# A change to a kernel

A Trainium2 kernel in raw Bass. Each change is traced through the code before it is run; then its result is given, and at the end why.

## The inputs

From the reference program:

~~~python
D_MODEL = 1024
BATCH = 1
SEQ = 256
DEPTH = 1
N_META = 16
BLOCK = 128
WINDOW = 128
ATTN_PAD = BLOCK - N_META
ATTN_WIDTH = D_MODEL // 2
HEAD_DIM = 64
N_Q_HEADS = ATTN_WIDTH // HEAD_DIM
N_KV_HEADS = 2
GQA = N_Q_HEADS // N_KV_HEADS
KV_WIDTH = N_KV_HEADS * HEAD_DIM
SSM_WIDTH = D_MODEL - ATTN_WIDTH
SSM_CH = 16
SSM_GROUPS = SSM_WIDTH // SSM_CH
SSM_STATE = 64
DT_MIN = 0.001
DT_MAX = 0.1
IN_WIDTH = ATTN_WIDTH + 2 * KV_WIDTH + SSM_WIDTH
PEER_HEADS = 8
PEER_N_KEYS = 128
PEER_EXPERTS = PEER_N_KEYS * PEER_N_KEYS
PEER_TOPK = 16
PEER_DK = 256
PEER_HALF = PEER_DK // 2
PEER_CHUNK = 256
NORM_EPS = 1e-6
MASK_VALUE = -1e30
DEPTH_2 = 2
A_HEADS = D_MODEL // (2 * HEAD_DIM)
B_HEADS = D_MODEL // (4 * HEAD_DIM)
C_HEADS = D_MODEL // (2 * HEAD_DIM)
D_HEADS = D_MODEL // (2 * HEAD_DIM)
D_KV_HEADS = D_HEADS // 4
A_W = A_HEADS * HEAD_DIM
B_W = B_HEADS * 2 * HEAD_DIM
C_W = C_HEADS * HEAD_DIM
D_W = D_HEADS * HEAD_DIM
D_KV_W = D_KV_HEADS * HEAD_DIM
MOBA_TOPK = 3
def setup_inputs(seed=0):
    out = dict(first_inputs(seed))
    for name, value in second_inputs(seed + 1).items():
        if name != "x":
            out[name + "_2"] = value
    return out
def setup_inputs(seed=0):
    import zlib
    import numpy as np
    out = dict(_drawn_inputs(seed))
    spreads = {}
    factors = {'q_norm_g': 3.518,
     'k_norm_g': 3.047,
     'attn_sinks': 38.056,
     'ssm_a_re': 8.0,
     'ssm_glu_b': 5.324,
     'attn_out_g': 3.241,
     'ssm_out_g': 3.164,
     'norm2_g': 3.062,
     'qkn_e_2': 6.618,
     'lam_e_2': 3.998,
     'subln_e_2': 4.211,
     'ln_o_2': 3.708,
     'qkn_o_2': 8.0,
     'phi_pe_2': 7.138}
    for name, (base, spread) in spreads.items():
        noise = np.random.default_rng([zlib.crc32(name.encode()), seed]).standard_normal(out[name].shape)
        drawn = base * np.exp(spread * noise) if base else spread * noise
        out[name] = jnp.asarray(drawn.astype(out[name].dtype))
    for name, factor in factors.items():
        out[name] = (out[name] * factor).astype(out[name].dtype)
    return out
~~~

## The kernel

This version passes the check below. Parts that the changes do not touch are left out, as marked.

~~~python
from contextlib import ExitStack
import numpy as np
import concourse.bass as bass
from concourse import mybir
ALU = mybir.AluOpType
ACT = mybir.ActivationFunctionType
AX = mybir.AxisListType
F32 = mybir.dt.float32
U32 = mybir.dt.uint32
P = 128
D = 1024
KT = D // P
# ... lines 13 to 29 left out
NKEY = 128
# ... lines 31 to 37 left out
for _name, _w in (("norm1", KT), ("mix", KT), ("ln_e", KT), ("ln_o", KT), ("norm2", KT), ("qn", 1), ("kn", 1),
# ... lines 39 to 61 left out
class Weights:
    def __init__(self, nc, core, ring, dram):
# ... lines 64 to 66 left out
        self.next = 0
        self.done_with = {}
    def free(self, i, sem, value):
        self.done_with[i] = (sem, value)
    def pump(self, sync):
        while self.next < len(LOADS) and (self.next < RING or self.next - RING in self.done_with):
            i = self.next
            m, c, n = LOADS[i]
            if i >= RING:
                sync.wait_ge(*self.done_with[i - RING])
            src = self.dram[m].rearrange("(k p) n -> p k n", p=P)
            sync.dma_start(self.ring[:, i % RING, 0:src.shape[1], 0:n],
                           src[:, :, c:c + n]).then_inc(self.loaded[i % RING], 16)
            self.next += 1
    def wait(self, pe, i):
        pe.wait_ge(self.loaded[i % RING], 16 * (i // RING + 1))
    def at(self, i, k, a, b):
        return self.ring[:, i % RING, k, a:b]
class Signal:
    def __init__(self, sem):
        self.sem, self.total = sem, 0
class Span:
    def __init__(self, signal):
        self.of, self.base = signal, signal.total
    def add(self, n=1):
        self.of.total += n
        return self.of.sem, n
    def at(self, n):
        return self.of.sem, self.base + n
class Chain:
    def __init__(self, eng, sem):
        self.eng, self.sem, self.n = eng, sem, 0
    def step(self, ins):
        self.mark(ins)
        self.wait()
    def mark(self, ins):
        self.n += 1
        ins.then_inc(*self.sem.add())
    def wait(self, behind=0):
        if self.n > behind:
            self.eng.wait_ge(*self.sem.at(self.n - behind))
def bc(ap, n):
    return ap.unsqueeze(2).to_broadcast([ap.shape[0], ap.shape[1], n])
def bm(ap, n):
    return ap.unsqueeze(1).to_broadcast([ap.shape[0], n, ap.shape[1]])
class Room:
    def __init__(self, nc, at, end):
        self.nc, self.start, self.at, self.end = nc, at, at, end
    def sb(self, name, shape, dt=F32):
        size = -(-int(np.prod(shape[1:])) * 4 // 32) * 32
        assert self.at + size <= self.end, (name, self.at + size - self.end)
        a = self.nc.alloc_sbuf_tensor_at(name, shape, dt, offset=self.at)
        self.at += size
        return a
class Tensors:
    def __init__(self, nc, core):
        self.nc, self.core, self.signals = nc, core, {}
        self.pe, self.dve, self.act, self.pool, self.sp = nc.tensor, nc.vector, nc.scalar, nc.gpsimd, nc.sync
    def sem(self, name):
        if name not in self.signals:
            self.signals[name] = Signal(self.core.enter_context(self.nc.semaphore(name)))
        return Span(self.signals[name])
    def col(self, name):
        return self.cols[:, slice(*COLS[name])]
    def row(self, name):
        return self.rows[:, slice(*ROWS[name])]
class Stage:
    def __init__(self, t, name):
        self.t, self.name = t, name
    def sb(self, name, shape, dt=F32):
        return self.t.room.sb(f"{self.name}_{name}", shape, dt)
    def sem(self, name):
        return self.t.sem(name)
    def __enter__(self):
        self.mark = self.t.room.at
        return self
    def __exit__(self, *a):
        self.t.room.at = self.mark
def steps(*programs):
    live = list(programs)
# ... lines 147 to 152 stand in the diff
        owed += per
        while owed >= 1.0:
            next(other, None)
            owed -= 1.0
        yield
def one_by_one(*stages):
    for stage in stages:
        yield from stage()
def paced(*stages):
    for stage, rate in stages:
        lane, owed, live = stage(), 0.0, True
        while live:
            owed += rate
            while owed >= 1.0 and live:
                owed -= 1.0
                live = next(lane, lane) is not lane
            yield
def run(lane):
# ... lines 171 to 177 stand in the diff
    banks = ((t.PS[0], t.PS[1]), (t.PS[3], t.PS[4]), (t.PS[2],))[T]
    per = KT // len(banks)
    def act():
        t.act.wait_ge(t.constants, 32)
        t.act.wait_ge(t.tokens[T], 16)
        t.ach.step(t.act.activation(xn, x, ACT.Square, accum_out=t.ssq[0:rows, T:T + 1]))
        t.act.activation(t.root[0:rows, T:T + 1], t.ssq[0:rows, T:T + 1], ACT.Sqrt, bias=t.col("eps")[0:rows],
                         scale=1.0 / D).then_inc(*rooted.add())
        yield
        t.act.wait_ge(*normed.at(1))
        t.act.activation(xn, x, ACT.Copy, scale=t.rstd[0:rows, T:T + 1]).then_inc(*normed.add())
        yield
    def pe():
        yield
        t.pe.wait_ge(*normed.at(2))
        for h, bank in enumerate(banks):
            for k in range(per):
                ins = t.pe.transpose(bank[:, k * rows:(k + 1) * rows], xn[:, (per * h + k) * P:(per * h + k + 1) * P],
                                     t.ident[0:rows, 0:rows])
            ins.then_inc(*turned.add())
        yield
    def dve():
        t.dve.wait_ge(*rooted.at(1))
        t.dve.reciprocal(t.rstd[0:rows, T:T + 1], t.root[0:rows, T:T + 1]).then_inc(*normed.add())
        yield
        yield
        for h, bank in enumerate(banks):
            t.dve.wait_ge(*turned.at(h + 1))
            t.dve.tensor_tensor(t.XT[:, per * h:per * h + per, c0:c0 + rows],
                                bank[:, 0:per * rows].rearrange("p (k m) -> p k m", k=per),
                                bc(t.col("norm1")[:, per * h:per * h + per], rows), ALU.mult).then_inc(*placed.add())
        t.placed1[T] = placed.at(len(banks))
        yield
    return steps(act(), dve(), pe())
def project_u(t):
    summed, copied = t.sem("u_summed"), t.sem("u_copied")
    banks = (t.PS[5], t.PS[0], t.PS[1], t.PS[2])
    t.u_ready = copied
    def pe():
        for T in range(3):
            t.pe.wait_ge(*t.placed1[T])
        t.w.wait(t.pe, 0)
        for a in range(4):
            for k in range(KT):
                ins = t.pe.matmul(banks[a][:, 0:TOK], t.w.at(0, k, a * P, (a + 1) * P), t.XT[:, k, :], start=k == 0,
                                  stop=k == KT - 1)
                if k == KT // 2 - 1:
                    yield
            ins.then_inc(*summed.add())
            if a == 3:
                t.w.free(0, *summed.at(4))
            yield
    def act():
        for a in range(4):
            yield
            t.act.wait_ge(*summed.at(a + 1))
            t.act.activation(t.uT[:, a, :], banks[a][:, 0:TOK], ACT.Copy).then_inc(*copied.add())
            yield
    return steps(pe(), act())
def project_qkv(t, T):
    summed, copied = t.sem("qkv_summed"), t.sem("qkv_copied")
    c0 = META + T * P
    qb = t.PS[3] if T == 0 else t.PS[1]
    def pe():
        t.w.wait(t.pe, 1)
        t.pe.wait_ge(*t.u_ready.at(4))
        if T == 1:
            t.pe.wait_ge(*t.qkv_ready[0])
        for k in range(KT):
            ins = t.pe.matmul(t.PS[0][:, 0:256], t.XT[:, k, c0:c0 + P], t.w.at(1, k, 0, 256), start=k == 0,
                              stop=k == KT - 1)
            if k == KT // 2 - 1:
                yield
        ins.then_inc(*summed.add())
        if T == 0:
            yield
            for k in range(KT):
                ins = t.pe.matmul(t.PS[1][0:META, 0:256], t.XT[:, k, 0:META], t.w.at(1, k, 0, 256), start=k == 0,
                                  stop=k == KT - 1)
                if k == KT // 2 - 1:
# ... lines 258 to 281 left out
        for _ in range(4):
# ... lines 283 to 288 left out
    return steps(pe(), act())
def head_norm1(t, T):
    squared, rooted, normed, turned, placed = (
        t.sem(x) for x in ("h_squared", "h_rooted", "h_normed", "h_turned", "h_placed"))
    hd = lambda a: a.rearrange("p (h d) -> p h d", d=DH)
    n = 2 if T == 0 else 1
    def act():
# ... lines 296 to 301 left out
        t.act.wait_ge(*normed.at(1))
        t.act.activation(t.hrt[:, 0:10], t.hss[:, 0:10], ACT.Sqrt, bias=t.col("eps"),
                         scale=1.0 / DH).then_inc(*rooted.add())
        if T == 0:
            t.act.wait_ge(*normed.at(2))
            t.act.activation(t.hrt[0:META, 10:12], t.hss[0:META, 10:12], ACT.Sqrt, bias=t.col("eps")[0:META],
                             scale=1.0 / DH).then_inc(*rooted.add())
        yield
    def dve():
        yield
        t.dve.wait_ge(*squared.at(1))
        t.dve.tensor_reduce(t.hss[:, 0:10], hd(t.hsq[:, :]), AX.X, ALU.add).then_inc(*normed.add())
        if T == 0:
            t.dve.wait_ge(*squared.at(2))
            t.dve.tensor_reduce(t.hss[0:META, 10:12], hd(t.hsqm[:, :]), AX.X, ALU.add).then_inc(*normed.add())
        yield
        t.dve.wait_ge(*rooted.at(n))
# ... lines 319 to 322 left out
        t.dve.tensor_tensor(hd(t.qx[:, :]), hd(t.qn[:, T, :]), bc(t.hrs[:, 0:8], DH), ALU.mult).then_inc(*normed.add())
        for x in range(2):
            ins = t.dve.tensor_tensor(t.kx[:, :, x, :], hd(t.kv[:, T, 0:P]), bc(t.hrs[:, 8:10], DH), ALU.mult)
        ins.then_inc(*normed.add())
        if T == 0:
            for x in range(2):
                ins = t.dve.tensor_tensor(t.kxm[:, :, x, :], hd(t.kvm[:, 0:P]), bc(t.hrs[0:META, 10:12], DH), ALU.mult)
            ins.then_inc(*normed.add())
# ... lines 331 to 344 left out
    def pe():
# ... lines 346 to 349 left out
        t.pe.wait_ge(*normed.at(n + 1))
# ... lines 351 to 355 left out
        t.pe.wait_ge(*normed.at(n + 2))
        for g in range(2):
            ins = t.pe.transpose(t.PS[3][:, g * P:(g + 1) * P], t.kx[:, g].rearrange("p x d -> p (x d)"), t.ident[:, :])
        if T == 0:
            t.pe.wait_ge(*normed.at(n + 3))
# ... lines 361 to 365 left out
    return steps(act(), dve(), pe())
def attention1(t, T):
    scored, least, expd, sunk, turned, placed, mixed, written = (
        t.sem(x) for x in ("a_scored", "a_least", "a_expd", "a_sunk", "a_turned", "a_placed", "a_mixed", "a_written"))
# ... lines 370 to 465 left out
    return steps(pe(), dve(), act())
def mix_attention(t, T):
    rooted, turned, placed, summed, added = (
        t.sem(x) for x in ("m_rooted", "m_turned", "m_placed", "m_summed", "m_added"))
    f = load_of("w_out", T)
    banks = (t.PS[3], t.PS[2])
    def pe():
        t.pe.wait_ge(*t.attn_ready[T])
        t.pe.wait_ge(*t.heads_ready[1])
        for a in range(4):
            ins = t.pe.transpose(t.PS[2][:, a * P:(a + 1) * P], t.attn[T][:, a * P:(a + 1) * P], t.ident[:, :])
        ins.then_inc(*turned.add())
        yield
        yield
        for c in range(2):
            t.pe.wait_ge(*placed.at(1))
            t.w.wait(t.pe, f + c)
            for k in range(4):
                ins = t.pe.matmul(banks[c][:, :], t.mT[:, k, :], t.w.at(f + c, k, 0, 512), start=k == 0, stop=k == 3)
            ins.then_inc(*summed.add())
            yield
    def act():
        t.act.wait_ge(*t.attn_ready[T])
        t.ach.step(t.act.activation(t.zs[:, :, :].rearrange("p a m -> p (a m)"), t.attn[T][:, :], ACT.Square,
                                    accum_out=t.ssq[:, 3:4]))
        t.act.activation(t.root[:, 3:4], t.ssq[:, 3:4], ACT.Sqrt, bias=t.col("eps"),
                         scale=1.0 / 512).then_inc(*rooted.add())
        yield
    def dve():
        yield
        t.dve.wait_ge(*turned.at(1))
        t.dve.tensor_tensor(t.mT[:, :, :], t.PS[2][:, :].rearrange("p (a m) -> p a m", a=4),
                            bc(t.col("mix")[:, 0:4], P), ALU.mult).then_inc(*placed.add())
        t.dve.wait_ge(*rooted.at(1))
        t.dch.step(t.dve.reciprocal(t.rstd[:, 3:4], t.root[:, 3:4]))
        yield
        yield
        for c in range(2):
            t.dve.wait_ge(*summed.at(c + 1))
            t.dve.scalar_tensor_tensor(t.X[:, T, c * 512:(c + 1) * 512], banks[c][:, :], t.rstd[:, 3:4],
                                       t.X[:, T, c * 512:(c + 1) * 512], ALU.mult, ALU.add).then_inc(*added.add())
            yield
        t.half_added[T] = added.at(2)
    return steps(pe(), act(), dve())
def tables(t, W=SPAN + 1):
# ... lines 511 to 513 left out
    dts, turns, sines, folded = (t.sem(x) for x in ("t_dts", "t_turns", "t_sines", "t_folded"))
# ... lines 515 to 519 left out
        for _ in range(4):
# ... lines 521 to 580 left out
    return steps(act(), dve())
def ssm(t, T):
# ... lines 583 to 588 left out
    driven, rotated, scanned, back, read, kept, geld, gated, sigd, closed = (
        t.sem(x) for x in ("s_driven", "s_rotated", "s_scanned", "s_back", "s_read", "s_kept", "s_geld",
# ... lines 591 to 689 left out
        for _ in range(4):
# ... lines 691 to 734 left out
    return steps(pe(), dve(), pool(), act())
def close_mixer(t, T):
    squared, summed, rooted, added, turned, placed, normed = (
        t.sem(x) for x in ("c_squared", "c_summed", "c_rooted", "c_added", "c_turned", "c_placed", "c_normed"))
# ... lines 739 to 762 left out
    def act():
# ... lines 764 to 767 left out
        t.act.activation(t.root[:, 4:5], t.PS[6][:, 0:1], ACT.Sqrt, bias=t.col("eps"),
                         scale=1.0 / 512).then_inc(*rooted.add())
# ... lines 770 to 773 left out
        t.act.activation(t.root[:, 5:6], t.ssq[:, 5:6], ACT.Sqrt, bias=t.col("eps"),
                         scale=1.0 / D).then_inc(*rooted.add())
        yield
    def dve():
        yield
        t.dve.wait_ge(*t.half_added[T])
        t.dve.wait_ge(*rooted.at(1))
# ... lines 781 to 793 left out
        t.dve.wait_ge(*rooted.at(2))
        t.dve.wait_ge(*added.at(2))
        t.dve.reciprocal(t.rstd[:, 5 + T:6 + T], t.root[:, 5:6]).then_inc(*normed.add())
        t.dve.wait_ge(*normed.at(1))
        t.dve.scalar_tensor_tensor(t.HN[:, T, :], t.X[:, T, :], t.rstd[:, 5 + T:6 + T], t.row("norm2"), ALU.mult,
                                   ALU.mult).then_inc(*normed.add())
        t.rstd_ready[T], t.tokens_normed[T] = normed.at(1), normed.at(2)
        yield
    return steps(pe(), act(), dve())
def query(t, T):
    queried, qcopied, turned, placed, scored = (
        t.sem(x) for x in ("q_queried", "q_copied", "q_turned", "q_placed", "q_scored"))
# ... lines 806 to 809 left out
    def pe():
# ... lines 811 to 843 left out
        yield from project(0)
        yield from score(0)
        yield from project(1)
        for u in range(1, NQ):
            if u + 1 < NQ:
                yield from project(u + 1)
            yield from score(u)
    def act():
# ... lines 852 to 877 left out
        yield from wait_for(0)
# ... lines 879 to 883 left out
        yield from wait_for(1)
        for u in range(1, NQ):
            copy(u)
            if u + 1 < NQ:
                yield from wait_for(u + 1)
# ... lines 889 to 893 left out
    return steps(pe(), act())
class Peer:
    NI, RD, G = QT * PH, 3, 2
    def __init__(self, t, room, rows, slots):
# ... lines 898 to 908 left out
        self.expd, self.dotted, self.geld, self.acted, self.diagd, self.spent, self.total = (
            t.sem(x) for x in ("expd", "dotted", "geld", "acted", "diagd", "spent", "total"))
        self.chosen = t.chosen = t.sem("chosen")
        self.landed = [t.sem(f"rows_landed{i}") for i in range(slots)]
    def slot(self, n):
        return self.rows[:, n % self.slots, :]
    def top16(self, vals, inds, x, rest):
# ... lines 916 to 918 left out
        ch.step(dve.match_replace(rest, vals[:, 0:8], x, -3.0e38))
        ch.step(dve.max(vals[:, 8:16], rest))
        ch.step(dve.max_index(inds[:, 8:16], vals[:, 8:16], rest))
    def best_keys(self, it, side):
        t = self.t
        T, h = divmod(it, PH)
        t.dve.wait_ge(*t.head_scored[T].at(h + 1 if h < 2 else h // 2 + 2))
        rest = self.pairs[:, 1].rearrange("p a b -> p (a b)")[:, 0:NKEY]
        self.top16(self.v[:, side, :], self.iu[:, side, :], t.S[:, 2 * h + side, :], rest)
# ... lines 928 to 1047 left out
    def begin(self):
        for it in range(2):
            for part in range(4):
                self.choose(it, part)
            if it == 0:
                self.weigh(0)
            yield
def norm_transpose(nc, core, name, t, src, gain, groups, weights, meta=None, first=None):
# ... lines 1056 to 1061 left out
    with Stage(t, name) as s:
# ... lines 1063 to 1067 left out
        summed, mean, root, normed, turned, placed, vchain, achain = (
            s.sem(x) for x in ("summed", "mean", "root", "normed", "turned", "placed", "vchain", "achain"))
        with nc.Block(no_gpsimd_drain=True) as block:
# ... lines 1071 to 1088 left out
            def _(dve):
# ... lines 1090 to 1102 left out
                for n, (a, rows, _, i) in enumerate(parts):
                    if groups:
# ... lines 1105 to 1110 left out
                        for g in range(G):
                            ins = dve.tensor_scalar(xn[0:rows, i, g * w:(g + 1) * w], a[:, g * w:(g + 1) * w],
                                                    rstd[0:rows, i * G + g:i * G + g + 1], None, ALU.mult)
                            ins.then_inc(*normed.add())
# ... lines 1115 to 1118 left out
            def _(pe):
                for n, (a, rows, _, i) in enumerate(parts):
                    if groups:
                        pe.wait_ge(*normed.at(G * (n + 1)))
# ... lines 1123 to 1132 left out
class HeadNorms:
    def __init__(self, s, groups):
        self.groups = groups
        self.offs = [0]
        for a, _ in groups:
# ... lines 1138 to 1140 left out
        self.squared, self.mean, self.root = s.sem("h_squared"), s.sem("h_mean"), s.sem("h_root")
        self.steps = s.sem("h_steps")
# ... lines 1143 to 1155 left out
    def vector(self, dve, first, end):
        if self.chain is None:
            self.chain = Chain(dve, self.steps)
# ... lines 1159 to 1171 left out
def project(nc, core, name, t, jobs, weights, loads=(), ahead=None, norms=(), spans=None):
    with Stage(t, name) as s:
        summed, out_v, out_a, landed = (s.sem(x) for x in ("summed", "out_v", "out_a", "landed"))
# ... lines 1175 to 1237 left out
def head_norm(nc, core, name, t, parts, weights, ready=()):
    with Stage(t, name) as s:
# ... lines 1240 to 1246 left out
        squared, mean, root, normed, turned, placed, vchain = (
            s.sem(x) for x in ("squared", "mean", "root", "normed", "turned", "placed", "vchain"))
# ... lines 1249 to 1254 left out
        with nc.Block(no_gpsimd_drain=True) as block:
# ... lines 1256 to 1273 left out
            def _(dve):
# ... lines 1275 to 1285 left out
                def scale(n):
# ... lines 1287 to 1298 left out
                    dve.sem_inc(*normed.add())
# ... lines 1300 to 1315 left out
            def _(pe):
                nd = 0
                for i, (n, heads, _, _, _) in enumerate(turns):
                    rows = parts[n][0].shape[0]
                    pe.wait_ge(*normed.at(n + 1))
# ... lines 1321 to 1328 left out
def attention(nc, core, name, t, units, outs, weights, bias, sinks=None, twice=None):
    NU = len(units)
    R = 3
    with Stage(t, name) as s:
# ... lines 1333 to 1341 left out
        scored, least, expd, sunk, counted, turned, placed, mixed, written, vch = (
            s.sem(x) for x in ("scored", "least", "expd", "sunk", "counted", "turned", "placed", "mixed",
# ... lines 1344 to 1468 left out
def even_gates(nc, core, t, pj, o3, weights):
    with Stage(t, "egate") as s:
# ... lines 1471 to 1475 left out
        sgz, lams, lexp, vch, squared, mean, root = (
            s.sem(x) for x in ("sgz", "lams", "lexp", "vch", "squared", "mean", "root"))
# ... lines 1478 to 1516 left out
def odd_gates(nc, core, t, pj, branches, weights):
    with Stage(t, "ogate") as s:
# ... lines 1519 to 1521 left out
        opened, vch = s.sem("opened"), s.sem("vch")
# ... lines 1523 to 1547 left out
def compress(nc, core, t, pj, ck, weights):
    NC = 15
    with Stage(t, "cmp") as s:
# ... lines 1551 to 1557 left out
        loaded, doubled, turned, placed, hidden, pcopied, active, done, vch = (
            s.sem(x) for x in ("loaded", "doubled", "turned", "placed", "hidden", "pcopied", "active", "done",
# ... lines 1560 to 1606 left out
                        rhs = KC[:, 2 * x:2 * x + 2, 2 * j:2 * j + 16 * (NC - 1) + 1:16]
                        ins = pe.matmul(t.PS[5][:, x * 2 * NC:(x + 1) * 2 * NC].rearrange("p (h n) -> p h n", h=2),
                                        w1[:, x, j, :], rhs, start=j == 0, stop=j == 15)
                ins.then_inc(*hidden.add())
                pe.wait_ge(*active.at(2))
                for x in range(2):
                    for h in range(2):
                        ins = pe.matmul(t.PS[6][0:NC, (2 * x + h) * DH:(2 * x + h + 1) * DH],
                                        hid[:, x, h * NC:(h + 1) * NC], w2[:, x, :], start=True, stop=True)
                ins.then_inc(*done.add())
            @block.scalar
            def _(act):
                act.wait_ge(*hidden.at(2))
                act.wait_ge(*pcopied.at(1))
                for x in range(2):
                    act.activation(hid[:, x, :], t.PS[5][:, x * 2 * NC:(x + 1) * 2 * NC], ACT.Silu,
                                   bias=pcol[:, x:x + 1]).then_inc(*active.add())
def first_block(t, dram):
    t.constants, t.late, t.ssm_in, t.keys_in = (
        t.core.enter_context(t.nc.semaphore(x)) for x in ("constants_in", "late_in", "ssm_in", "keys_in"))
    t.tokens = [t.core.enter_context(t.nc.semaphore(f"tokens_in{i}")) for i in range(3)]
    t.dch, t.ach, t.pch = (Chain(e, t.sem(x)) for e, x in ((t.dve, "dve_chain"), (t.act, "act_chain"),
                                                           (t.pool, "pool_chain")))
    t.placed1, t.qkv_ready, t.heads_ready, t.attn_ready, t.half_added = ({} for _ in range(5))
    t.mixed_ready, t.x_turned, t.rstd_ready, t.tokens_normed, t.scores_ready = ({} for _ in range(5))
    t.head_scored = [t.sem(f"head_scored{T}") for T in range(QT)]
    area = t.area
    t.COS, t.SIN = (area.sb(x, [P, ST, SPAN + 1]) for x in ("cos", "sin"))
    t.br, t.bi = (area.sb(x, [P, 4, P]) for x in ("br", "bi"))
    t.cpr, t.cnr, t.cni = (area.sb(x, [P, ST, 2 * SC]) for x in ("cpr", "cnr", "cni"))
    t.diagd = area.sb("diagd", [P, 4, P])
    start = area.at
    t.a4, t.b4 = (area.sb(x, [P, 2, SPAN]) for x in ("a4", "b4"))
    t.v2, t.r2 = area.sb("v2", [P, 2, SPAN]), area.sb("r2", [P, 2, 2, SPAN])
    over = Room(t.nc, start, area.at)
    t.qs, t.qT = over.sb("qs", [P, 512]), over.sb("qT", [P, 4, P])
    start = area.at
    t.g4 = area.sb("g4", [P, 2, 4, P])
    t.xt = Room(t.nc, start, area.at).sb("xt", [P, KT, P])
    t.uT = area.sb("uT", [P, 4, TOK])
    t.zT, t.sg, t.mT, t.zs = (area.sb(x, [P, 4, P]) for x in ("zT", "sg", "mT", "zs"))
    t.small = area.sb("small", [P, 12, ST])
    t.last, t.state, t.st4 = area.sb("last", [P, 2, ST]), area.sb("state", [P, 2, ST]), area.sb("st4", [P, 4, ST])
    t.ssq, t.root, t.rstd = (area.sb(x, [P, 8]) for x in ("ssq", "root", "rstd"))
    t.S = area.sb("S", [P, 2 * PH, NKEY])
    t.HN = area.sb("HN", [P, QT, D])
    start = area.at
    t.keys = area.sb("keys", [P, 2 * PH, NKEY])
    over = Room(t.nc, start, area.at)
    t.cr, t.ci, t.ct = (over.sb(x, [P, ST, 2 * SC]) for x in ("cr", "ci", "ct"))
    attn1 = area.sb("attn1", [P, 512])
    slots = (area.end - area.at - 12000) // (2 * D * 4)
    start = area.at
    rows = area.sb("expert_rows", [P, slots, 2 * D])
    over = Room(t.nc, start, area.at)
    peer = Peer(t, area, rows, slots)
    print("slots", slots, area.end - area.at, over.end-over.at)
    t.window = over.sb("window", [P, 2 * P + META])
    t.xm = over.sb("xm", [META, D])
    t.xmn = Room(t.nc, over.at, over.end).sb("xmn", [META, D])
    t.qn, t.kv, t.kvm = over.sb("qn", [P, QT, 512]), over.sb("kv", [P, QT, 256]), over.sb("kvm", [META, 256])
    t.XT = over.sb("x_t1", [P, KT, TOK])
    t.qx, t.kx, t.kxm = over.sb("qx", [P, 512]), over.sb("kx", [P, 2, 2, DH]), over.sb("kxm", [META, 2, 2, DH])
    t.hsq, t.hsqm = over.sb("hsq", [P, 640]), over.sb("hsqm", [META, P])
    t.hss, t.hrt, t.hrs = (over.sb(x, [P, 12]) for x in ("hss", "hrt", "hrs"))
    t.QTt, t.KTt = over.sb("QTt", [P, QT, 4, P]), over.sb("KTt", [P, 2, SEQ + META])
    t.as_, t.ap = (over.sb(x, [P, 3, SEQ + META]) for x in ("as", "ap"))
    t.apt = over.sb("apt", [P, 2, 3, P])
    t.nsink, t.amn, t.adsk, t.aden, t.arden = (over.sb(x, [P, PH]) for x in ("nsink", "amn", "adsk", "aden", "arden"))
    t.attn = [over.sb("attn0", [P, 512]), attn1]
    print("over", over.end-over.at)
    for a, n in ((t.ident[:, :], "ident"), (t.cols[:, :], "cols")):
        t.act.dma_start(a, dram[n]).then_inc(t.constants, 16)
    for a, n in ((t.rows[:, :], "rows"), (t.window[:, :], "window")):
        t.act.dma_start(a, dram[n]).then_inc(t.late, 16)
    for a, n in ((t.br, "b_re"), (t.bi, "b_im"), (t.cr, "c_re"), (t.ci, "c_im")):
        t.act.dma_start(a[:, :, :], dram[n]).then_inc(t.ssm_in, 16)
    t.sp.dma_start(t.X[:, 0, :], dram["x"][0:P, :]).then_inc(t.tokens[0], 16)
    t.sp.dma_start(t.xm[:, :], dram["meta_tokens"]).then_inc(t.tokens[2], 16)
    t.sp.dma_start(t.X[:, 1, :], dram["x"][P:SEQ, :]).then_inc(t.tokens[1], 16)
# ... lines 1687 to 1701 stand in the diff
    run(mixer)
# ... lines 1703 to 1718 stand in the diff
            for a, m in ((t.bias[:, :, :], "alibi"), (t.count[:, :], "count"), (t.cbias[:, :, :, :], "cbias")):
                t.sp.dma_start(a, dram[m]).then_inc(bias_in, 16)
        t.w.pump(t.sp)
    for engine in (t.pe, t.dve, t.act, t.pool, t.sp):
        engine.wait_ge(*peer.total.at(2 * QT))
    t.dve.wait_ge(bias_in, 48)
def second_block(nc, core, t, dram, out, w):
    def pairs_of(src, c, gain, scaled, dst):
        return [(src[:, q, c:c + 512].rearrange("p (h d) -> p h d", d=DH),
                 [(2 * a, gain, scaled, dst[:, a, q * P:(q + 1) * P]) for a in range(4)]) for q in range(QT)]
    def heads_of(src, starts):
        return [(src[:, q, c:c + (P if c > 2560 else 512)].rearrange("p (h d) -> p h d", d=DH),
                 QT * (c // CHUNK) + q) for c in starts for q in range(QT)]
    def causal(Qt, Kt, Vs, vcol, width, of_out, cols_of, kv=None, vw=DH):
        units = []
        for q in range(QT):
            for h in range(8):
                b = DH * (h % 2)
                g = h // 2 if kv is None else kv(h)
                ks = [(Kt[b:b + DH, g, n * P:(n + 1) * P], Vs[:, n, vcol(h):vcol(h) + vw])
                      for n in range(q + 1)]
                units.append((Qt[b:b + DH, h // 2, q * P:(q + 1) * P], ks, None, of_out(q, h), cols_of(h)))
        return units
    hcols = lambda h: (h * DH, (h + 1) * DH)
    alibi = lambda i, s=lambda h: h: t.bias[:, s(i % 8), P:] if i < 8 else t.bias[:, s(i % 8), :]
    norm_transpose(nc, core, "n4", t, t.X, "ln_e", 1, w)
    with Stage(t, "ev") as s1:
        pj = s1.sb("proj", [P, QT, 4096])
        project(nc, core, "p5", t, natural_jobs(t, w, "w_in_e", pj), w,
                norms=heads_of(pj, (0, 512, 2048, 2560)), spans={5: (0, 4), 13: (4, 8)})
        g4 = t.col("qkn_e")
        with Stage(t, "ev1") as s2:
            T = [s2.sb(f"T{i}", [P, 4, SEQ]) for i in range(2)]
            head_norm(nc, core, "hn2", t, pairs_of(pj, 0, g4[:, 0:1], True, T[0])
                      + pairs_of(pj, 512, g4[:, 1:2], False, T[1]), w, ready=range(4))
            attention(nc, core, "a2", t,
                      causal(T[0], T[1], pj, lambda h: 1024 + h * DH, 512, lambda q, h: q, hcols),
                      [(t.mixed[:, q, 0:512].rearrange("p (h d) -> p h d", d=DH), None) for q in range(QT)],
                      w, alibi, twice=lambda i: t.count[:, P:] if i < 8 else t.count[:, :])
        with Stage(t, "ev2") as s2:
            o3 = s2.sb("o3", [P, QT, 8, 2 * DH])
            T = [s2.sb(f"T{i}", [P, 4, SEQ]) for i in range(2)]
            head_norm(nc, core, "hn3", t, pairs_of(pj, 2048, g4[:, 2:3], True, T[0])
                      + pairs_of(pj, 2560, g4[:, 3:4], False, T[1]), w, ready=range(4))
            attention(nc, core, "a3", t,
                      causal(T[0], T[1], pj, lambda h: 3072 + (h // 2) * P, 512, lambda q, h: 2 * q + h // 4,
                             lambda h: ((h % 4) * P, (h % 4 + 1) * P), vw=P),
                      [(o3[:, q, 4 * c:4 * c + 4, :], None) for q in range(QT) for c in range(2)],
                      w, lambda i: alibi(i, lambda h: 2 * (h // 2) + 1))
            even_gates(nc, core, t, pj, o3, w)
    norm_transpose(nc, core, "n5", t, t.mixed, None, 0, w)
    project(nc, core, "p6", t, natural_jobs(t, w, "w_out_e", t.X, "add"), w)
    norm_transpose(nc, core, "n6", t, t.X, "ln_o", 1, w)
    with Stage(t, "od") as s1:
        pj = s1.sb("proj", [P, QT, 3864])
        O = [s1.sb(f"O{i}", [P, QT, 8, DH]) for i in range(3)]
        project(nc, core, "p7", t, natural_jobs(t, w, "w_in_o", pj), w,
                norms=heads_of(pj, (0, 512, 2048, 2816, 3072)), spans={5: (0, 4), 13: (4, 10)})
        g6 = t.col("qkn_o")
        with Stage(t, "od1") as s2:
            T = [s2.sb(f"T{i}", [P, 4, SEQ]) for i in range(2)]
            head_norm(nc, core, "hn4", t, pairs_of(pj, 0, g6[:, 0:1], True, T[0])
                      + pairs_of(pj, 512, g6[:, 1:2], False, T[1]), w, ready=range(4))
            attention(nc, core, "a4", t,
                      causal(T[0], T[1], pj, lambda h: 1024 + h * DH, 512, lambda q, h: q, hcols),
                      [(t.mixed[:, q, 0:512].rearrange("p (h d) -> p h d", d=DH), None) for q in range(QT)],
                      w, alibi)
        with Stage(t, "od2") as s2:
            QD = s2.sb("QD", [P, 4, SEQ])
            KS, KW = s2.sb("KS", [P, 2, SEQ]), s2.sb("KW", [P, 2, SEQ])
            KC = s2.sb("KC", [P, 2, 15])
            ck = s2.sb("ck", [15, 2, 2, DH])
            compress(nc, core, t, pj, ck, w)
            parts = pairs_of(pj, 2048, g6[:, 2:3], True, QD)
            for q in range(QT):
                tok = slice(q * P, (q + 1) * P)
                for c, gi, dst in ((2816, 4, KS), (3072, 5, KW)):
                    parts.append((pj[:, q, c:c + P].rearrange("p (h d) -> p h d", d=DH),
                                  [((g,), g6[:, gi:gi + 1], False, dst[:, g, tok]) for g in range(2)]))
            parts.append((ck[:, 0], [((g,), g6[:, 3:4], False, KC[:, g, :]) for g in range(2)]))
# ... lines 1799 to 1850 left out
def layout(i):
# ... lines 1852 to 1857 left out
    col("norm1", tiles(i["norm1_g"][0]))
# ... lines 1859 to 1901 left out
def kernel(**inputs):
    import concourse.bacc as bacc
    from concourse.bass_utils import run_bass_kernel_spmd
    arrays = {k: np.ascontiguousarray(a) for k, a in layout({k: np.asarray(a) for k, a in inputs.items()}).items()}
# ... lines 1906 to 1912 left out
~~~

## The check

Each version is built for the chip and then run in the instruction-level simulator with its race detector on. The run must end, and the outputs must be finite and agree with the reference within bounds. A version can fail by a data race, a semaphore race, a deadlock, NaN or inf, wrong values, a read of memory that it has not written, or a refusal by the build. The simulator fills memory that was never written with NaN and refuses most reads of bytes that still belong to an earlier tile.

## Change 1, to the kernel above

~~~diff
--- before.py
+++ after.py
@@ -147,6 +147,8 @@
     while live:
         live = [p for p in live if next(p, live) is not live]
         yield
+def side_by_side(*lanes):
+    yield from steps(*lanes)
 def beside(main, other, per):
     owed = 0.0
     for _ in main:
@@ -171,7 +173,7 @@
     for _ in lane:
         pass
 def norm1(t, T):
-    turned, placed, rooted, normed = (t.sem(x) for x in ("n_turned", "n_placed", "n_rooted", "n_normed"))
+    turned, placed, rooted, normed = (t.sem(f"{x}{T}") for x in ("n_turned", "n_placed", "n_rooted", "n_normed"))
     rows, c0 = (META, 0) if T == 2 else (P, META + T * P)
     x = t.xm[:, :] if T == 2 else t.X[:, T, :]
     xn = t.xmn[:, :] if T == 2 else t.HN[:, T, :]
@@ -1687,15 +1689,17 @@
     t.w.pump(t.sp)
     table = tables(t)
     next(table)
-    run(beside(one_by_one(lambda: norm1(t, 0), lambda: norm1(t, 2)), table, 0.5))
-    run(beside(norm1(t, 1), table, 0.5))
+    run(beside(side_by_side(norm1(t, 0), norm1(t, 1), norm1(t, 2)), table, 0.5))
+    next(table)
+    next(table)
     inputs = project_u(t)
     for _ in range(3):
         next(inputs)
-    mixer = one_by_one(lambda: inputs, lambda: project_qkv(t, 0), lambda: project_qkv(t, 1),
+    mixer = one_by_one(lambda: side_by_side(table, inputs), lambda: project_qkv(t, 0), lambda: project_qkv(t, 1),
                        lambda: head_norm1(t, 0), lambda: attention1(t, 0), lambda: head_norm1(t, 1),
                        lambda: mix_attention(t, 0), lambda: attention1(t, 1))
-    run(beside(table, mixer, 1))
+    for _ in range(3):
+        next(mixer)
     t.sp.wait_ge(*t.folded)
     t.sp.dma_start(t.keys[:, :, :], dram["keys"]).then_inc(t.keys_in, 16)
     run(beside(ssm(t, 0), mixer, 1.2))
@@ -1703,16 +1707,20 @@
     t.w.pump(t.sp)
     run(close_mixer(t, 0))
     t.w.pump(t.sp)
-    run(query(t, 0))
-    run(peer.begin())
+    asked, started = query(t, 0), peer.begin()
+    for _ in range(7):
+        next(asked)
+    next(started)
+    for _ in range(7):
+        next(asked)
+    next(started)
     t.w.pump(t.sp)
     peer.gathers()
-    rest = paced((lambda: mix_attention(t, 1), 1.0), (lambda: ssm(t, 1), 1.0), (lambda: close_mixer(t, 1), 1.0),
-                 (lambda: query(t, 1), 0.7))
+    rest = paced((lambda: asked, 2.0), (lambda: mix_attention(t, 1), 1.0), (lambda: ssm(t, 1), 1.0),
+                 (lambda: close_mixer(t, 1), 1.0), (lambda: query(t, 1), 0.7))
     bias_in = t.core.enter_context(t.nc.semaphore("bias_in"))
     for n, _ in enumerate(steps(peer.vector(), peer.scalar(), peer.tensor())):
-        if n >= 6:
-            next(rest, None)
+        next(rest, None)
         if n == 140:
             assert 1 in t.scores_ready
             t.sp.wait_ge(*t.mixed_ready[1])
~~~

### Trace

1. The diff, hunk by hunk.
   - `side_by_side` is added; it delegates to `steps`.
   - `norm1` names its four semaphores per `T`: `n_turned0` to `n_normed2`.
   - The three `norm1` lanes are emitted together at table rate 0.5, then come two more `next(table)`. The table's rest goes into `mixer` beside `inputs`, and three `next(mixer)` replace the run of `beside(table, mixer, 1)`.
   - `query(t, 0)` and `peer.begin()` are emitted as 7 + 1 + 7 + 1 nexts. The remaining query heads `rest` at rate 2.0, and the guard `n >= 6` goes.

2. Do the `norm1` semaphores mix between lanes? All three generators are built before any emission. With one shared name every `Span` would have base 0 and meet the others' increments. With `{x}{T}` each has its own signal. T=0: `rooted` 1, `normed` 1 (reciprocal) and 2 (Copy), `turned` 1 and 2, `placed` 1 and 2. T=2 has one bank, so `turned` and `placed` reach 1, and `placed.at(len(banks))` asks 1. Eight signals are added; the Trainium skill gives 256 per core. The full count cannot be formed, but the shared names in `t.signals` keep growth small.

3. Queue order of the lanes. Round 1 emits for each T: ACT Square and Sqrt, DVE reciprocal. Round 2 emits ACT `wait normed.at(1)` and Copy, then PE `wait normed.at(2)` and transposes. Round 3 emits DVE `wait turned` and the placement. Can a queue wait on something behind itself? DVE reciprocals for 0, 1 and 2 need only round-1 ACT work, ACT Copies need only those reciprocals, and PE needs only Copies. All `tokens` DMAs are issued earlier by SP. No cycle.

4. Memory of the lanes. Banks are 0,1 / 3,4 / 2, all distinct. `ssq`, `root` and `rstd` use column T. `xn` is `HN[:, 0]`, `HN[:, 1]` or `xmn`. XT columns are 16:144, 144:272 and 0:16. Square and Copy both write `xn`; `t.ach.step` waits for Square's completion before anything later on ACT. The chain is one counter on one engine, so interleaved steps keep exact values 1, 2, 3. `project_u` waits `placed1[0..2]` before writing banks 5, 0, 1, 2. Placement has by then read banks 0 to 4. This closes.

5. Table count. One `norm1` yields four times: rounds 1 to 3, then the round in which `dve` ends. The old runs gave 8/2 + 4/2 = 6, plus the first, 7. Now the outer `steps` yields 5 times, giving 2 nexts with 0.5 owed; plus 1 and plus 2 makes 5. The bare `next` calls stay below the old 7, although the old ones had a default. Three mixer nexts bring the table to 8.

6. Is `t.folded` set by next 8? `t.sp.wait_ge(*t.folded)` formerly followed a table run to its end. If more yields existed and the attribute were set last, the build would stop. The body of `tables` is left out, so this cannot be decided here. The printed part shows four idle yields in one lane, consistent with a lane count near eight. A remainder would be emitted in `mixer` beside `ssm(t, 0)`.

7. Does `project_u` still come early enough for `ssm`? `inputs` takes 3 nexts directly and 3 inside the mixer, so 6. PE yields twice per `a`; next 6 emits the second half of a=2. `side_by_side(table, inputs)` continues when `table` ends, because `steps` drops finished lanes. The a=3 matmuls come within the following mixer nexts, as `beside` advances them at 1.2 per `ssm` step. `w.free(0, ...)` comes with a=3; `run(mixer)` finishes it before the later pumps. The reader of `uT` in `ssm` is left out.

8. Query against `begin`. `best_keys` waits `head_scored[T].at(1)` for h=0 and `.at(2)` for h=1. These are DVE waits on ACT or PE work of units 0 and 1. `begin` emits `choose(0, 0..3)` and `weigh(0)` before its first yield, and `choose(1, ...)` before its second. If `weigh` puts a wait on ACT, unit 0's score copy must stand before it; 7 nexts have then been emitted. The query body is left out, but the order `project(0)`, `score(0)`, `project(1)` puts unit 0 first.

9. Can `peer.scalar` sit on ACT ahead of unit 2's copy that DVE needs? `peer.vector` may choose item 2 at an early step and wait `.at(3)`. The first `rest` next follows the first peer step and emits two query nexts, and so on. A cycle needs an ACT wait, in these first steps, on DVE work behind that choice. Those lines are left out. The 2.0 rate and dropping `n >= 6` bring the copies forward. The question stays possible, with no printed line showing the failure.

10. Weights. Query(0) used to be fully emitted before the pump that precedes `peer.gathers()`; now only 14 nexts are. `pump` stops where `done_with[next - RING]` is absent. Could a `w_out` load for T=1 be held back until n == 140, behind `t.sp.wait_ge(*t.mixed_ready[1])`? That would be a cycle: PE of `mix_attention(t, 1)` waits for the load. It needs those loads' slots to be freed by query units not yet emitted. RING and LOADS are left out. After 14 nexts the printed order has projected units 0 and 1, probably unit 2 too, so the earliest query slots are likely free. Not decided.

11. PSUM and overlays of `mix_attention(t, 1)`. It writes banks 2 and 3 on PE with no wait on query(0)'s copies. Is a race new? Formerly six peer steps stood before it, and these concern the first items only; begin chose only items 0 and 1. The last units' copies for heads 6 and 7 were therefore most likely not covered by those steps, which suggests that bank ownership or the query's own waits cover the case. Emission within `paced` is sequential, so query(0) still wholly precedes mix on PE and ACT. `qs` and `qT` lie over `a4`, `b4`, `v2`, `r2`; `ssm(t, 1)` again follows the whole query(0), in the same relative order. Its waits are left out.

12. The n == 140 assertion needs `query(t, 1)` finished. `rest` starts six steps earlier; the leftover query at 2.0 per step costs a few steps, so the balance is about even.

13. Weighing. The printed `norm1` rewrite closes fully. The riskiest new accesses are ACT and DVE waits of the peer steps beside an unfinished query(0), and the load held behind the n == 140 wait. The paced first entry `(lambda: asked, 2.0)` emits the missing copies immediately. A deadlock is the leading possible fault, followed by a build stop at `t.folded`; neither is shown by a printed line. The forecast is a pass, with moderate confidence.

Verdict before the run: it passes the check (chance of passing: 66 in 100).

### Result

The version passed the check.

## Why change 1 passed

A near version read memory that it had not written, or went out of bounds:

~~~text
RuntimeError: Attempt to read data for sbuf tensor root_85 (id: 42) accessed memory that's uninitialized
~~~

From that version to this one:

~~~diff
--- before.py
+++ after.py
@@ -174,5 +174,5 @@
         pass
 def norm1(t, T):
-    turned, placed, rooted, normed = (t.sem(x) for x in ("n_turned", "n_placed", "n_rooted", "n_normed"))
+    turned, placed, rooted, normed = (t.sem(f"{x}{T}") for x in ("n_turned", "n_placed", "n_rooted", "n_normed"))
     rows, c0 = (META, 0) if T == 2 else (P, META + T * P)
     x = t.xm[:, :] if T == 2 else t.X[:, T, :]
~~~

The easiest place to break is the emission of three `norm1` lanes together. `norm1` calls `t.sem` at once, and `Span` stores `signal.total` when it is built. All three calls in `side_by_side(norm1(t, 0), norm1(t, 1), norm1(t, 2))` run before any instruction is emitted. With shared names every base is 0, so each lane's `t.dve.wait_ge(*rooted.at(1))` asks for 1, and the first lane's Sqrt meets all three. The old code built each later lane after the earlier one had been emitted: `one_by_one` calls its lambdas in turn, and `norm1(t, 1)` came after the first `run`.

The line `t.sem(f"{x}{T}")` gives each lane its own counters, so each wait counts only its own lane's increments.

The near version differs in that line alone. Its message is an uninitialized read of `root_85`. The reader is likely the reciprocal of `T` = 1, which follows the one of `T` = 0 on the vector queue and reads `t.root[0:rows, T:T + 1]` before its own Sqrt wrote that column. The message names no instruction. The rule comes from the code: a `Span`'s base is right only if all earlier users of the signal have already been emitted.

On a chip. No chip run of this version is shown, and a pass in the simulator leaves that open.

The trace in hindsight. The forecast was right. Step 2 decided it: it saw that with one shared name "every `Span` would have base 0" and that the new names separate the lanes. It did not follow this to the unwritten `root` column that the near run shows. Steps 3 and 4 close queue order, banks and columns from printed lines. The recounts in steps 5 and 7 hold: five table nexts before the mixer, eight after it, six for `inputs`. One count is off by one: step 11 says that six peer steps stood before `mix_attention(t, 1)`, but the old guard `n >= 6` first held after the seventh peer step had been emitted. Nothing in the forecast hangs on it. Steps 6 and 8 to 12 rest on left-out lines, as does the `uT` reader in step 7; "four idle yields" in step 6 is a guess. The result settles, in the simulator, the doubts about `t.folded`, the peer waits and the held load.

To carry over. When lanes that ran one after another are built together before emission, check when each semaphore base is taken, and whether lanes that share a name would then wait for the same count.
